# Two-layer hybrid network with attention, convolution, state-space branches and gated FFN

A Trainium2 kernel in Tile, and a series of changes to it. Each change is traced through the code, then its result is given.

The kernel runs `DEPTH` = 2 layers over 512 tokens of width 1024, with attention, convolution and state-space branches, gates and a feed-forward part. `fetch_chunk` streams weights by DMA, `item_steps` turns each item into a float32r `hi` and a remainder `lo`, and `mm3` multiplies them in three matmuls into PSUM banks of the tags `mm` and `aux`. The state-space branch keeps `b_c`, `uts` and rotation tables in weight-sized slots and works through four octets, while the feed-forward part runs `plain_tile` on `xg2` first and then `pair_tile`, a seven-product block scheme on `ops`. The build orders engines and queues by the accesses to each tile, and a tile whose tag has no free slot waits until every access to an earlier holder has ended.

## The inputs

The reference program's inputs, by name, type and shape:

~~~text
x: float32 [1, 512, 1024]
norm_mix: float32 [2, 1024]
w_in: float32 [2, 1024, 5888]
b_gate: float32 [2, 3072]
attn_sinks: float32 [2, 8]
w_attn_o: float32 [2, 512, 1024]
conv_w: float32 [2, 3, 512]
w_conv_o: float32 [2, 512, 1024]
ssm_a_re: float32 [2, 32, 64]
ssm_a_im: float32 [2, 32, 64]
ssm_b_re: float32 [2, 32, 64, 16]
ssm_b_im: float32 [2, 32, 64, 16]
ssm_c_re: float32 [2, 32, 16, 64]
ssm_c_im: float32 [2, 32, 16, 64]
ssm_d: float32 [2, 512]
ssm_log_dt: float32 [2, 32]
w_ssm_glu: float32 [2, 512, 512]
w_ssm_o: float32 [2, 512, 1024]
w_mix_o: float32 [2, 1024, 1024]
norm_ffn: float32 [2, 1024]
w_ffn_in: float32 [2, 1024, 5632]
w_ffn_out: float32 [2, 2816, 1024]
norm_final: float32 [1024]
~~~

## The kernel

This version passes the check below. Parts that the changes do not touch are left out, as marked.

~~~python
from contextlib import ExitStack
import numpy as np
import concourse.bass as bass
import concourse.tile as tile
from concourse import mybir
from concourse._compat import with_exitstack
F32 = mybir.dt.float32
F32R = mybir.dt.float32r
I32 = mybir.dt.int32
AF = mybir.ActivationFunctionType
ALU = mybir.AluOpType
PSUM = bass.MemoryType.PSUM
P = 128
D = 1024
S = 512
DEPTH = 2
KT = D // P
NH = 8
NKV = 2
HD = 64
NB = S // P
ROT = 16
HALF = ROT // 2
THETA = 500000.0
CW = 512
GRP = 16
NSTATE = 64
TJ = 4
NCK = S // TJ
FFN = 2816
EPS = 1e-6
SSM_AT = [
    (1, 2, 13, 15, 18, 22, 31),
    (14, 15, 17, 19, 22, 26, 32),
    (18, 19, 22, 24, 27, 30, 33),
    (23, 24, 27, 29, 31, 34, 35),
]
TAB_AT = [(0, 3), (20, 21)]
ATT_AT, ATT_LAG = (0, 1, 3, 5, 7), 4
FGROUPS = [(0, 6), (6, 12), (12, 18), (18, 22)]
NPLAIN = 6
FIRST = 2
NF = FFN // P
HS = S // 2
OFF_K, OFF_V, OFF_CB, OFF_CC, OFF_CX, OFF_U, OFF_G = 512, 640, 768, 1280, 1792, 2304, 2816
V_NM, V_NF, V_BG, V_CW, V_SD, V_SK, V_LEN = 0, 8, 16, 40, 52, 56, 64
V_FIN = DEPTH * V_LEN
V_ALL = V_FIN + 8
@with_exitstack
def hybrid_kernel(ctx, tc, xin, wst, wsp, vec, ssp, ssb, sbt, cst, out):
    nc = tc.nc
    V, A, T = nc.vector, nc.scalar, nc.tensor
    cp = ctx.enter_context(tc.tile_pool(name="cp", bufs=1))
    wp = ctx.enter_context(tc.tile_pool(name="wp", bufs=3))
    up = ctx.enter_context(tc.tile_pool(name="up", bufs=1))
    sp = ctx.enter_context(tc.tile_pool(name="sp", bufs=2))
    ps = ctx.enter_context(tc.tile_pool(name="ps", bufs=1, space=PSUM))
    dr = ctx.enter_context(tc.tile_pool(name="dr", bufs=1, space=bass.MemoryType.DRAM))
    NU2 = 58
    NHI, NLO, NRAW, NPART = 5, 5, 2, 5
    AHEAD, FETCHED = 48, 2
    def u2(shape, dt=F32, name="u2"):
        return up.tile(shape, dt, tag="u2", bufs=NU2, name=name)
    def mmps(shape, name):
        return ps.tile(shape, F32, tag="mm", bufs=4, name=name)
    def auxps(shape, name):
        return ps.tile(shape, F32, tag="aux", bufs=4, name=name)
    def small(shape, name, dt=F32, bufs=2):
        return sp.tile(shape, dt, tag=name, bufs=bufs, name=name)
    vecs = cp.tile([P, V_ALL], F32, name="vecs")
    csts = cp.tile([P, 4 * P + NB * ROT + 2 * GRP], F32, name="csts")
    mask = csts[:, 0 : 3 * P]
    ident = csts[:, 3 * P : 4 * P]
    rope = csts[:, 4 * P : 4 * P + NB * ROT].rearrange("p (n two e) -> p n two e", n=NB, two=2)
    same_h = csts[:, 4 * P + NB * ROT :].rearrange("p (g h) -> p g h", g=2)
    ones = cp.tile([P, P], F32, name="ones")
    nc.gpsimd.memset(ones, 1.0)
    A.activation(small([P, 1], "warm"), ones[:, 0:1], AF.Square)
    pwarm = mmps([P, P], "pwarm")
    for _ in range(9):
        T.matmul(pwarm, ones, ones, start=True, stop=True)
    items = []
    def plan(*sizes):
        for n in sizes:
            items.append((plan.chunks, n))
            plan.chunks += 1
    plan.chunks = 0
    pairs = 0
    for l in range(DEPTH):
        plan(*[1024] * 22)
        for b in range(3):
            plan(*([1024] * KT + [S] * 12 if b == 2 else [1024] * 2 + [S, 1024] * 6 + [S] * 2))
        plan(*[1024] * KT)
        for f0, f1 in FGROUPS:
            for f in range(f0, f1):
                if f < NPLAIN:
                    plan(1024, 1024)
                else:
                    items.append((pairs, None))
                    pairs += 1
            per = 8 // (f1 - f0)
            plan(*[per * (f1 - f0) * P] * (8 // per))
    plan(1024)
    ready = []
    loaded = [0]
    raws = []
    def wraw(name, dt=F32):
        return wp.tile([P, 1024], dt, tag="part", bufs=NPART, name=name)
    def whi(name="whi", dt=F32R):
        return wp.tile([P, 1024], dt, tag="whi", bufs=NHI, name=name)
    def wlo(name="wlo", dt=F32R):
        return wp.tile([P, 1024], dt, tag="wlo", bufs=NLO, name=name)
    def fetch_chunk(queue=nc.sync, parts=1):
        i, n = items[loaded[0]]
        loaded[0] += 1
        if n is None:
            r1, r2, h4 = wraw("r1"), wraw("r2"), u2([P, S], F32R, "h4")
            nc.gpsimd.dma_start(r2, wsp[i, :, 1024:2048])
            nc.gpsimd.dma_start(h4, wsp[i, :, 2048 : 2048 + S])
            nc.gpsimd.dma_start(r2, wsp[i, :, 2048:3072], accum_op=ALU.add)
            nc.gpsimd.dma_start(r1, wsp[i, :, 0:1024])
            raws.append((i, r1, r2, h4))
            return None
        raw = wp.tile([P, 1024], F32, tag="raw", bufs=NRAW, name="raw")
        n //= parts
        cuts = [slice(j * n, (j + 1) * n) for j in range(parts)]
        for c in cuts:
            dma = queue.dma_start(raw[:, c], wst[i, :, c])
        raws.append((raw, cuts))
        return dma
    def lo_of(lo, raw, hi):
        V.tensor_tensor(out=lo, in0=raw, in1=hi.bitcast(F32), op=ALU.subtract)
        return lo
    def rest_of(lo, hi, src):
        A.activation(lo, hi.bitcast(F32), AF.Copy, scale=-1.0)
        nc.gpsimd.dma_start(lo, src, accum_op=ALU.add)
        return lo
    fetched = [0]
    def item_steps():
        if not raws:
            fetch_chunk()
        got = raws.pop(0)
        while sum(1 + (len(x) > 3) for x in raws) < fetched[0] and loaded[0] < len(items):
            fetch_chunk()
        if len(got) == 2:
            raw, cuts = got
            hi, lo = whi(), wlo()
            for c in cuts:
                A.copy(hi[:, c], raw[:, c])
                yield
                lo_of(lo[:, c], raw[:, c], hi[:, c])
                yield
            ready.append((cuts[-1].stop * 3 // P, (hi, lo)))
            return
        i, r1, r2, h4 = got
        a, b = slice(0, S), slice(S, 2 * S)
        p4 = (h4, rest_of(u2([P, S], F32R, "l4"), h4, wsp[i, :, 2048 : 2048 + S]))
        yield
        h1 = whi("h1")
        A.copy(h1, r1)
        r3 = wraw("r3")
        V.tensor_tensor(out=r3[:, a], in0=r2[:, a], in1=r1[:, a], op=ALU.add)
        yield
        V.tensor_tensor(out=r3[:, b], in0=r3[:, a], in1=r1[:, b], op=ALU.add)
        yield
        h2 = whi("h2")
        A.copy(h2, r2)
        p1 = (h1, lo_of(wlo("l1"), r1, h1))
        yield
        h3 = whi("h3")
        A.copy(h3, r3)
        p2 = (h2, lo_of(wlo("l2"), r2, h2))
        yield
        p3 = (h3, lo_of(wlo("l3"), r3, h3))
        part = lambda p, c: (p[0][:, c], p[1][:, c])
        ready.append((44,
            dict(a11=part(p1, a), a12=part(p1, b), s1=part(p2, a), s3=part(p2, b),
                 s2=part(p3, a), s4=part(p3, b), a22=part(p4, a))
        ))
        yield
    def load_chunk():
        for _ in item_steps():
            pass
    feeding = []
    def feed(steps=1000):
        while steps and sum(n for n, _ in ready) < AHEAD and (feeding or raws or loaded[0] < len(items)):
            if not feeding:
                feeding.append(item_steps())
            if next(feeding[0], "end") == "end":
                feeding.pop()
            steps -= 1
    def take():
        while not ready:
            feed(1)
        return ready.pop(0)[1]
    def chunk():
        w = take()
        feed()
        return w
    def mm3(o, w, x, start, stop, more=False):
        (wh, wl), (xh, xl) = w, x
        for i, (a, b) in enumerate(((wh, xh), (wh, xl), (wl, xh))):
            T.matmul(o, a, b, start=start and i == 0, stop=stop and i == 2, skip_group_check=more)
    def gemm(o, w, kcols, xs):
        n = len(xs)
        for k in range(n):
            c = kcols(k)
            mm3(o, (w[0][:, c], w[1][:, c]), xs[k], k == 0, k == n - 1)
    def split(src, scale, shape=(P, S), hi=None, lo=None, on_v=False):
        if hi is None:
            hi, lo = u2(list(shape), F32R, "hi"), u2(list(shape), F32R, "lo")
        if scale is None:
            A.copy(hi, src)
            V.tensor_tensor(out=lo, in0=src, in1=hi.bitcast(F32), op=ALU.subtract)
        else:
            if on_v:
                V.tensor_scalar(out=hi, in0=src, scalar1=scale, scalar2=None, op0=ALU.mult)
            else:
                A.activation(hi, src, AF.Copy, scale=scale)
            V.scalar_tensor_tensor(
                out=lo, in0=src, scalar=scale, in1=hi.bitcast(F32), op0=ALU.mult, op1=ALU.subtract
            )
        return hi, lo
    def norm_accumulate(x, ssum, n=S):
        sq = u2([P, n], F32, "sq")
        A.activation(sq, x, AF.Square)
        if ssum is None:
            return sq
        V.tensor_tensor(out=ssum, in0=ssum, in1=sq, op=ALU.add)
        return ssum
    def norm_steps(ssum, got, n=NB, bank=auxps):
        pm = bank([P, n], "pm")
        parts = ssum if isinstance(ssum, list) else [ssum]
# ... lines 234 to 257 left out
        for i in range(n):
            T.transpose(pr[:, i * P : (i + 1) * P], y[:, i : i + 1].to_broadcast([P, P]), ident)
        got += [y, pr]
        yield
    def broadcast_of(pr, want_r2=False):
        rb = u2([P, S], F32, "rb")
        A.copy(rb, pr)
        r2 = None
        if want_r2:
            r2 = u2([P, S], F32, "r2")
            V.tensor_tensor(out=r2, in0=rb, in1=rb, op=ALU.mult)
        return rb, r2
    def vcol(l, base, i):
        return vecs[:, l * V_LEN + base + i : l * V_LEN + base + i + 1]
    def ts(out, in0, s1, s2, o0, o1=None):
        if s2 is None:
            V.tensor_scalar(out=out, in0=in0, scalar1=s1, scalar2=None, op0=o0)
        else:
            V.tensor_scalar(out=out, in0=in0, scalar1=s1, scalar2=s2, op0=o0, op1=o1)
        return out
    def tt(out, a, b, op):
        V.tensor_tensor(out=out, in0=a, in1=b, op=op)
        return out
    def stt(out, a, s, b, o0, o1):
        V.scalar_tensor_tensor(out=out, in0=a, scalar=s, in1=b, op0=o0, op1=o1)
        return out
    KC = lambda k: slice(k * P, (k + 1) * P)
    PARTS = [(g2, j) for g2 in range(2) for j in range(TJ)]
    def rows_of_part(g2, j):
        return slice((g2 * TJ + j) * GRP, (g2 * TJ + j + 1) * GRP)
    xt = [u2([P, S], F32, "x") for _ in range(KT)]
    fetch_chunk(nc.scalar, 2)
    for k in range(KT):
        nc.sync.dma_start(xt[k], xin[:, k])
        if k == 0:
            nc.sync.dma_start(vecs, vec)
        if k == 3:
            fetch_chunk()
    xg = []
    first = item_steps()
    with tc.manual_schedule(engines={mybir.EngineType.DVE, mybir.EngineType.Activation}):
        for k in range(KT):
            if k == 4:
                load_chunk()
                third = fetch_chunk()
            if k < 2:
                next(first)
# ... lines 305 to 307 left out
            if k == 1:
                next(first, None)
    with tc.issue_after(third.ins):
        nc.sync.dma_start(csts, cst)
    def u_products(ssum):
        pus, got = [auxps([P, S], "pu") for _ in range(4)], []
        norm = norm_steps(ssum, got, bank=mmps)
        for kk in range(4):
            w = chunk()
            for k2 in range(2):
                k = 2 * kk + k2
                for o in range(4):
                    c = slice(k2 * S + o * P, k2 * S + (o + 1) * P)
                    mm3(pus[o], (w[0][:, c], w[1][:, c]), xg[k], k == 0, k == KT - 1)
                if k == 5:
                    next(norm)
        return pus, norm, got
    b_cs = []
    def u_evacuated(pus, norm, got):
        b_cs.append(wraw("b_c").rearrange("p (i q h) -> p i q h", i=4, q=16))
        nc.sync.dma_start(b_cs[-1], ssb[:, len(b_cs) - 1])
        next(norm)
        rb, r2 = broadcast_of(got[1], True)
        uts = []
        for o in range(4):
            if o % 2 == 0:
                both = wraw("uts").rearrange("p (o q c) -> p o q c", o=2, q=4)
            u = u2([P, TJ, NCK], F32, "uperm")
            tt(
                u.rearrange("p j c -> p c j"), pus[o].rearrange("p (c j) -> p c j", j=TJ),
                rb.rearrange("p (c j) -> p c j", j=TJ), ALU.mult,
            )
            ut = both[:, o % 2]
            for g2, jr in PARTS:
                (nc.sync if o == 3 else nc.gpsimd).dma_start(ut[rows_of_part(g2, jr)], u[g2::2, TJ - 1 - jr])
            uts.append(ut)
        return uts, got[0], rb, r2
    def q_products(pq, ws, kks, ns):
        for kk in kks:
            for n in ns:
                for k in (2 * kk, 2 * kk + 1):
                    c = slice((k % 2) * S, (k % 2) * S + S)
                    mm3(
                        pq[n], [xg[k][i][:, n * P : (n + 1) * P] for i in range(2)],
                        [ws[kk][i][:, c] for i in range(2)], k == 0, k == KT - 1,
                    )
    def first_products(ssum):
        u = u_products(ssum)
        pq, ws = [mmps([P, S], "pqb") for _ in range(NB - 1)], [chunk()]
        q_products(pq, ws, [0], range(NB - 1))
        u = u_evacuated(*u)
        ws.append(chunk())
        q_products(pq, ws, [1], range(NB - 1))
        pq.append(mmps([P, S], "pqb"))
        q_products(pq, ws, [0, 1], [NB - 1])
        return u + ((pq, ws),)
    fetched[0] = FETCHED
    ssum = None
    for k in range(KT):
        ssum = norm_accumulate(xt[k], ssum)
    uts, rcol, rb, r2, qprod = first_products(ssum)
    NQ = 16
    LQ = DEPTH * NQ
    sspt = cp.tile([P, 3, LQ], F32, name="sspt")
    with tc.issue_after(third.ins):
        nc.sync.dma_start(sspt, ssp)
    hb = cp.tile([P, DEPTH, 24], F32, name="hb")
    sink8 = cp.tile([P, DEPTH, NH], F32, name="sink8")
# ... lines 376 to 379 left out
    def tiny(dt=F32, shape=(P, LQ)):
        _n[0] += 1
        return cp.tile(list(shape), dt, name=f"ssm_c{_n[0]}")
    def tmp(dt=F32, shape=(P, LQ)):
        return sp.tile(list(shape), dt, tag="ssm_tmp", bufs=8, name="ssm_tmp")
    MAGIC = 12582912.0
    def round_of(x, factor):
        k = tmp()
        ts(k, x, factor, MAGIC, ALU.mult, ALU.add)
        k2 = tmp()
        ts(k2, k, MAGIC, None, ALU.subtract)
        return k2
    def exp_of(x0):
# ... lines 393 to 402 left out
        ei = sp.tile([P, LQ], I32, tag="ssm_ei", bufs=1, name="ssm_ei")
# ... lines 404 to 420 left out
        def poly(n0):
            cs = [(-1) ** i / fact[2 * i + n0] for i in range(7)]
            p = ts(tmp(), h2, cs[6], None, ALU.mult)
            for i in range(5, 0, -1):
                p = stt(tmp(), p, cs[i], h2, ALU.add, ALU.mult)
            return p, cs[0]
# ... lines 427 to 431 left out
    def double_angle(c, s):
        s2 = stt(tiny(), s, 2.0, c, ALU.mult, ALU.mult)
        t = tt(tmp(), s, s, ALU.mult)
        c2 = ts(tiny(), t, -2.0, 1.0, ALU.mult, ALU.add)
        return c2, s2
# ... lines 437 to 440 left out
    pw = cp.tile([P, 2, TJ + 1, LQ], F32, name="pw")
# ... lines 442 to 445 left out
    for lo_, hi_, by in ((2, 3, 1), (3, 5, 2)):
# ... lines 447 to 450 left out
        t1 = sp.tile([P, 4, LQ], F32, tag="pw_t1", bufs=1, name="pw_t1")
        t2 = sp.tile([P, 4, LQ], F32, tag="pw_t2", bufs=1, name="pw_t2")
# ... lines 453 to 479 left out
    pf = cp.tile([P, 2, TJ, LQ], F32, name="pf")
    fb = [f.unsqueeze(1).to_broadcast([P, TJ, LQ]) for f in (f_re, f_im)]
    p1 = [pw[:, i, 1 : TJ + 1] for i in range(2)]
    t1 = sp.tile([P, TJ, LQ], F32, tag="pw_t1", bufs=1, name="pw_t1")
    t2 = sp.tile([P, TJ, LQ], F32, tag="pw_t2", bufs=1, name="pw_t2")
# ... lines 485 to 493 left out
    pfs = cp.tile([P, 2, P], F32, name="pfs")
    A.copy(pfs, pft)
    pfd = dr.tile([TJ, DEPTH, NQ, 2, 2, NSTATE], F32, name="pfd")
    nc.sync.dma_start(pfd.rearrange("j l q i g s -> (j l q) (i g s)"), pfs.rearrange("p i n -> p (i n)"))
    bd = cp.tile([P, 2, NQ, 2, GRP], F32, name="bd")
    nc.gpsimd.memset(bd, 0.0)
    kpad = cp.tile([P, 2, 2 * TJ - 1, GRP], F32, name="kpad")
    nc.gpsimd.memset(kpad, 0.0)
    def cplx(o_re, o_im, a, b, t1, t2):
        tt(t1, a[0], b[0], ALU.mult)
        tt(t2, a[1], b[1], ALU.mult)
        tt(o_re, t1, t2, ALU.subtract)
        tt(t1, a[0], b[1], ALU.mult)
        tt(t2, a[1], b[0], ALU.mult)
        tt(o_im, t1, t2, ALU.add)
    def cplx_apart(o, a, b, shape, neg_im=False):
        t = u2([P, 2] + shape[1:], F32, "apt")
        t1, t2 = t[:, 0], t[:, 1]
        for i in range(2):
            tt(t1, a[0], b[i], ALU.mult)
            tt(t2, a[1], b[1 - i], ALU.mult)
            for g2 in range(2):
                rows = slice(g2 * 64, g2 * 64 + 64)
                if i == 0:
                    tt(o[0][rows, :, g2], t1[rows], t2[rows], ALU.subtract)
                elif neg_im:
                    stt(o[1][rows, :, g2], t1[rows], -1.0, t2[rows], ALU.mult, ALU.subtract)
                else:
                    tt(o[1][rows, :, g2], t1[rows], t2[rows], ALU.add)
    def ssm_params(l, store):
        qs = slice(l * NQ, (l + 1) * NQ)
        b_c = b_cs[l]
        fb = [f[:, qs].unsqueeze(2).to_broadcast([P, NQ, GRP]) for f in (f_re, f_im)]
        cplx_apart([bd[:, 0], bd[:, 1]], [b_c[:, 0], b_c[:, 1]], fb, [P, NQ, GRP])
        store.append(b_c)
    def ssm_tables(l, half, store):
        nq = NQ // 2
        qs = slice(l * NQ + half * nq, l * NQ + (half + 1) * nq)
        tc_, tn_ = (wraw("tab").rearrange("p (q c) -> p q c", q=nq) for _ in range(2))
        store.append((tc_, tn_))
        V.memset(tc_[:, :, 0:1], 1.0)
        V.memset(tn_[:, :, 0:1], 0.0)
        c, s = cph[:, qs], sph[:, qs]
        n = 1
        while n < NCK:
            t1 = u2([P, nq, NCK // 2], F32, "tabt")[:, :, :n]
            t2 = u2([P, nq, NCK // 2], F32, "tabt")[:, :, :n]
            ang = [v.unsqueeze(2).to_broadcast([P, nq, n]) for v in (c, s)]
            cplx(tc_[:, :, n : 2 * n], tn_[:, :, n : 2 * n], [tc_[:, :, :n], tn_[:, :, :n]], ang, t1, t2)
            n *= 2
            if n < NCK:
                s2, c2, t = small([P, nq], "ph_s"), small([P, nq], "ph_c"), small([P, nq], "ph_t")
                stt(s2, s, 2.0, c, ALU.mult, ALU.mult)
                tt(t, s, s, ALU.mult)
                ts(c2, t, -2.0, 1.0, ALU.mult, ALU.add)
                c, s = c2, s2
            if n == NCK // 2:
                yield
        yield
    def ssm_octet(l, o, ut, store, yso):
        b_c = store[0]
        bt, pt = u2([P, 2, 4, NSTATE], F32, "bt"), u2([P, 4, 2, NSTATE], F32, "pt")
        nc.sync.dma_start(bt, sbt[:, l, :, 4 * o : 4 * o + 4])
        for g2, j in PARTS:
            nc.sync.dma_start(
                pt[rows_of_part(g2, j)],
                pfd[j, l, 4 * o : 4 * o + 4, :, g2].unsqueeze(0).to_broadcast([GRP, 4, 2, NSTATE]),
            )
        qs = slice(4 * o, 4 * o + 4)
        q0 = l * NQ + 4 * o
        shape = [P, 4, TJ, GRP]
        apart = [P, 4, 2, TJ, GRP]
        flat = lambda x, q: x[:, q].rearrange("p g j h -> p (g j h)")
        def powers(j0):
            return [
                pw[:, i, j0 : j0 + TJ, q0 : q0 + 4].rearrange("p j q -> p q j").unsqueeze(3).to_broadcast(shape)
                for i in range(2)
            ]
        cl = [u2(apart, F32, "cl") for _ in range(2)]
        vt = [u2([P, 4, 2, NSTATE], F32, "vt") for _ in range(2)]
        for t in cl + vt:
            nc.gpsimd.memset(t, 0.0)
        cplx_apart(
            cl, [b_c[:, 2 + i, qs].unsqueeze(2).to_broadcast(shape) for i in range(2)], powers(0), shape, neg_im=True
        )
        yield
        cplx_apart(vt, [bt[:, i] for i in range(2)], [pt[:, :, i] for i in range(2)], [P, 4, NSTATE])
        yield
        pk = auxps([P, 2, TJ, GRP], "pk")
        for i in range(2):
            for q in range(4):
                T.matmul(
                    pk.rearrange("p g j h -> p (g j h)")[32 * q : 32 * q + 32],
                    bd[:, i, 4 * o + q].rearrange("p g h -> p (g h)"), flat(cl[i], q), start=i == 0, stop=i == 1,
                )
        stt(kpad[:, :, TJ - 1], same_h, vcol(l, V_SD, o), pk[:, :, 0], ALU.mult, ALU.add)
        A.copy(kpad[:, :, TJ:], pk[:, :, 1:])
        kd = dr.tile([2, GRP, 4, 2, (2 * TJ - 1) * GRP], F32, tag="kd", bufs=2, name="kd")
        nc.gpsimd.dma_start(
            kd.rearrange("g h q e n -> q (g h) (e n)"), kpad.rearrange("p g j h -> p (g j h)")
        )
        mt = u2([P, 4, 2, TJ * GRP], F32, "mt")
        for g2, jr in PARTS:
            nc.gpsimd.dma_start(
                mt[rows_of_part(g2, jr)],
                kd[g2, :, :, :, jr * GRP : (jr + TJ) * GRP],
            )
        yield
        pv = [auxps([P, 4, NCK], "pvv") for _ in range(2)]
        for i in range(2):
            for q in range(4):
                T.matmul(pv[i][:, q], vt[i][:, q].rearrange("p g s -> p (g s)"), ut[:, q], start=True, stop=True)
        tab = store[1 + o // 2]
        qt = slice((o % 2) * 4, (o % 2) * 4 + 4)
        tcs = [tab[i][:, qt] for i in range(2)]
        s4 = lambda name: u2([P, 4, NCK], F32, name)
        rt, w, t1, t2 = s4("s_r"), s4("s_w"), s4("s_t"), s4("s_t")
        A.copy(rt, r4[:, q0 : q0 + 4].unsqueeze(2).to_broadcast([P, 4, NCK]))
        V.memset(rt[:, :, 0:1], 0.0)
        z = [s4("s_z"), s4("s_z")]
        f2 = lambda x: x.rearrange("p q c -> p (q c)")
        for i in range(2):
            tt(t1, pv[i], tcs[0], ALU.mult)
            tt(t2, pv[1 - i], tcs[1], ALU.mult)
            tt(w, t1, t2, ALU.subtract if i else ALU.add)
            V.tensor_tensor_scan(
                out=f2(z[i]), data0=f2(rt), data1=f2(w), initial=0.0, op0=ALU.mult, op1=ALU.add
# ... lines 621 to 623 left out
        yield
        py = auxps([P, 4, NCK], "py")
        yj = u2([P, 4, NCK], F32, "yj")
        for q in range(4):
            T.matmul(py[:, q], mt[:, q].rearrange("p g n -> p (g n)"), ut[:, q], start=True, stop=False)
            for i in range(2):
                T.matmul(
                    py[:, q, 1:NCK], flat(cl[i], q), xs[i][:, q, 0 : NCK - 1], start=False, stop=(i == 1),
                )
        A.copy(yj, py)
        yd = u2([P, S], F32, "yd")
        for g2, j in PARTS:
            nc.gpsimd.dma_start(yd[g2::2, j * NCK : (j + 1) * NCK], yj[rows_of_part(g2, j)])
        yield
        y2 = u2([P, S], F32, "y2")
        A.activation(y2, yd, AF.Square)
        ts(y2, y2, 0.044715, 1.0, ALU.mult, ALU.add)
        tt(y2, y2, yd, ALU.mult)
        A.activation(y2, y2, AF.Tanh, scale=float(np.sqrt(2.0 / np.pi)))
        stt(yd, y2, 1.0, yd, ALU.add, ALU.mult)
        yield
        yso[o] = (yd, split(yd, 0.5))
        yield
    def ssm_layer(l, uts, yso):
        store = []
# ... lines 649 to 673 left out
    def q_rows(n, pq):
        q = u2([P, NH, HD], F32, "qr")
        A.activation(q, pq.rearrange("p (h d) -> p h d", d=HD), AF.Copy, scale=rcol[:, n : n + 1])
        return turn(q, n, NH)
    def kv_rows(n, pkv, vs):
        k_ = u2([P, 2 * NKV, HD], F32, "kr")
        r = rcol[:, n : n + 1]
        kin = pkv[:, 0:P].rearrange("p (h d) -> p h d", d=HD)
        for dup in range(2):
            A.activation(k_.rearrange("p (h two) d -> p h two d", two=2)[:, :, dup], kin, AF.Copy, scale=r)
        A.activation(vs[:, n], pkv[:, P : 2 * P], AF.Copy, scale=r)
        return turn(k_, n, 2 * NKV)
    def attention(l, n, qkf, vs, kt, ot):
# ... lines 687 to 691 left out
        for j in range(NKV):
            T.transpose(pk[:, j], qkf[1][:, j * P : (j + 1) * P], ident)
        toks = slice(n * P, (n + 1) * P)
        ko = slice((n % 2) * P, (n % 2) * P + P)
        split(pk, None, hi=kt[0][:, :, ko], lo=kt[1][:, :, ko])
        keys = slice(0, P) if n == 0 else slice(0, 2 * P)
        msk = mask[:, (n % 2) * P : (n % 2) * P + 256]
        yield
        def scores(k):
# ... lines 701 to 703 left out
            for hp in range(2):
                for i, (a, b) in enumerate(((0, 0), (0, 1), (1, 0))):
                    for par in range(2):
                        rows = slice(64 * par, 64 * par + 64)
                        T.matmul(
                            pS[par][:, hp, keys], qt[a][rows, 2 * k + hp], kt[b][rows, k, keys],
# ... lines 710 to 734 left out
        def turned(st):
            pts = []
            for kb in range(1 if n == 0 else 2):
                pT = auxps([P, 4, P], "pT")
                for h in range(4):
                    T.transpose(pT[:, h], st[h // 2][:, h % 2, kb * P : (kb + 1) * P], ident)
                pt = u2([P, 4, P], F32, "pt")
                A.copy(pt, pT)
                pts.append(pt)
            return pts
        def values(k, pts):
            po = auxps([P, 2, P], "po")
            for kb, pt in enumerate(pts):
                v = vs[:, n if kb == n % 2 else n - 1, k * HD : (k + 1) * HD]
                for par in range(2):
                    T.matmul(
                        po[64 * par : 64 * par + 64], v, pt[:, 2 * par : 2 * par + 2],
                        start=kb == 0, stop=kb == len(pts) - 1,
                    )
            for j in range(2):
                split(po[:, j], None, hi=ot[2 * k + j][0][:, toks], lo=ot[2 * k + j][1][:, toks])
# ... lines 756 to 765 left out
    for l in range(DEPTH):
# ... lines 767 to 770 left out
        def aside():
            for g in list(side):
                if next(g, "end") == "end":
                    side.remove(g)
        def run(units):
            for _ in units:
                aside()
# ... lines 778 to 798 left out
        def attention_layer():
            for t in range(3 * ATT_LAG + ATT_AT[-1] + 1):
                for n in range(NB):
                    if t - ATT_LAG * n in ATT_AT:
                        next(blocks[n])
                yield
# ... lines 805 to 828 left out
        def gate(b, m):
            pg = mmps([P, S], "pg")
            gemm(pg, chunk(), KC, xg)
            g = u2([P, S], F32, "g")
            tt(g, pg, rb, ALU.mult)
            A.activation(g, g, AF.Tanh, scale=0.5, bias=hb[:, l, b * 8 + m : b * 8 + m + 1])
            return g
# ... lines 836 to 850 left out
        def branch_units(b, op):
            before = None
            for m in range(KT + 1):
                g = gate(b, m) if m < KT else None
                if before is not None:
                    project(b, m - 1, op, before)
                    yield
                before = g
        g2 = []
        def gate_units():
            for m in range(KT):
                g2.append(gate(2, m))
                yield
# ... lines 864 to 894 left out
        if not last_layer:
            xspill = dr.tile([P, KT, S], F32, name="xspill")
        xg, ssum = [], None
        ops = []
        def halves_steps():
            for j in range(KT // 2):
                h1, h2 = u2([P, S], F32, "h1"), u2([P, S], F32, "h2")
                for h, k in ((h1, j), (h2, j + KT // 2)):
                    stt(h, xres[k], vcol(l, V_NF, k), rb2, ALU.mult, ALU.mult)
                yield
                b11, b12, b21, b22 = h1[:, :HS], h1[:, HS:], h2[:, :HS], h2[:, HS:]
                t12, t34 = u2([P, 2, HS], F32, "t12"), u2([P, 2, HS], F32, "t34")
                tt(t12[:, 0], b11, b12, ALU.subtract)
                stt(t12[:, 1], t12[:, 0], -1.0, b22, ALU.mult, ALU.subtract)
                tt(t34[:, 0], b22, b12, ALU.subtract)
                stt(t34[:, 1], t12[:, 1], -1.0, b21, ALU.mult, ALU.subtract)
                yield
                first = u2([P, 2, HS], F32R, "b11")
                A.copy(first[:, 0], b11)
                tt(first[:, 1], b11, first[:, 0].bitcast(F32), ALU.subtract)
                parts = []
                for t in (h2.rearrange("p (a c) -> p a c", a=2), t12, t34):
                    hi, lo = split(t, None, shape=(P, 2, HS))
                    parts += [(hi[:, i], lo[:, i]) for i in range(2)]
                    yield
                b21_, b22_, t1, t2, t3, t4 = parts
                ops.append(dict(b11=(first[:, 0], first[:, 1]), b21=b21_, b22=b22_, t1=t1, t2=t2, t3=t3, t4=t4))
                yield
        def hidden(ga, ub, hid):
            tt(ga, ga, ub, ALU.mult)
            hid.append(split(ga, None))
        def plain_tile(f, hid):
            pg, pu = mmps([P, S], "pfg"), mmps([P, S], "pfu")
            for p_ in (pg, pu):
                w = chunk()
                gemm(p_, w, KC, xg2)
                if f == 0:
                    next(norm2)
# ... lines 933 to 939 left out
            tt(ub, pu, r, ALU.mult)
            hidden(ga, ub, hid)
            yield
        def pair_tile(hid, beside):
            w = take()
            pb, pc, pd = mmps([P, HS], "pb"), mmps([P, HS], "pc"), auxps([P, 2, HS], "pd")
            ga, ub = u2([P, 2, HS], F32, "ga"), u2([P, 2, HS], F32, "ub")
            def product(o, a, b, start=True):
                n = len(ops)
                for k in range(n):
                    c = KC(k)
                    mm3(o, (w[a][0][:, c], w[a][1][:, c]), ops[k][b], start and k == 0, k == n - 1, more=not start)
                for g in list(beside):
                    if next(g, "end") == "end":
                        beside.remove(g)
                feed(2)
# ... lines 956 to 966 left out
            def evacuated():
                flat = lambda x: x.rearrange("p a c -> p (a c)")
                tt(ga, ga, pd, ALU.add)
                A.activation(ga, ga, AF.Silu)
                yield
                stt(ub, pb.unsqueeze(1).to_broadcast([P, 2, HS]), -1.0, ub, ALU.mult, ALU.subtract)
                yield
                hidden(flat(ga), flat(ub), hid)
                yield
            return evacuated()
        nonlocal_rb = []
        beside = []
        for gi, (f0, f1) in enumerate(FGROUPS):
            hid = []
            for f in range(f0, f1):
                if f < NPLAIN:
                    for _ in plain_tile(f, hid):
                        if f == 0 and nonlocal_rb:
                            rb2 = nonlocal_rb[0]
                            prep = halves_steps()
                        elif f > 0:
                            for _ in range(2):
                                next(prep, None)
                    continue
                if f == NPLAIN:
                    for _ in prep:
                        pass
                ev = pair_tile(hid, beside)
                for g in beside:
                    for _ in g:
                        pass
                beside = [ev]
            for g in beside:
                for _ in g:
                    pass
            beside = []
            nk = f1 - f0
            last = gi == len(FGROUPS) - 1
            per = 8 // nk
            wos = []
            begun = {}
            def ffn_products(m, toks, ks):
                if ks.start == 0:
                    begun[m] = mmps([P, toks.stop - toks.start], "pfo")
                j, w = m % per * nk, wos[m // per]
                for k in ks:
                    c = KC(j + k)
                    mm3(begun[m], (w[0][:, c], w[1][:, c]), [v[:, toks] for v in hid[k]], k == 0, k == nk - 1)
            def ffn_out(m, toks, ssum):
                if m not in begun:
                    ffn_products(m, toks, range(nk))
                px = begun.pop(m)
                xm = xres[m][:, toks]
                tt(xm, xm, px, ALU.add)
                if not last:
                    return None
                if not last_layer:
                    nc.sync.dma_start(xspill[:, m], xm)
                    xg.append(split(xm, vcol(l + 1, V_NM, m)))
                if last_layer and toks.start and m == 0:
                    return [ssum, norm_accumulate(xm, None, toks.stop - toks.start)]
                return norm_accumulate(xm, ssum, toks.stop - toks.start)
            if not (last and last_layer):
                for ks in (range(nk - 1), range(nk - 1, nk)):
                    for m in range(FIRST):
                        if ks.start == 0 and m % per == 0:
                            wos.append(chunk())
                        ffn_products(m, slice(0, S), ks)
                for m in range(KT):
                    if m >= FIRST and m % per == 0:
                        wos.append(chunk())
                    ssum = ffn_out(m, slice(0, S), ssum)
                continue
            halves = [slice(0, S // 2), slice(S // 2, S)]
            rs_ = [[], []]
            for m in range(KT):
                if m % per == 0:
                    wos.append(chunk())
                ssum = ffn_out(m, halves[0], ssum)
            def outputs(toks, r, on_v):
                pr = r[1]
                rb = u2([P, S // 2], F32, "rbo")
                A.copy(rb, pr)
                for m in list(range(2 * on_v, KT, 2)) + list(range(0, 2 * on_v, 2)):
                    y = u2([P, 2, S // 2], F32, "yout")
                    for j in range(2):
                        g = vecs[:, V_FIN + m + j : V_FIN + m + j + 1]
                        if m < 2 * on_v:
                            stt(y[:, j], xres[m + j][:, toks], g, pr, ALU.mult, ALU.mult)
                        else:
                            A.activation(y[:, j], xres[m + j][:, toks], AF.Copy, scale=g)
                            nc.gpsimd.tensor_tensor(out=y[:, j], in0=y[:, j], in1=rb, op=ALU.mult)
                    nc.sync.dma_start(out[:, m : m + 2, toks], y)
            norm0 = norm_steps(ssum, rs_[0], NB // 2)
            ssum = None
            for m in range(KT - 1, -1, -1):
                if m == per - 1:
                    wos[0] = chunk()
                ssum = ffn_out(m, halves[1], ssum)
                if m in (KT - 1, KT - 4):
# ... lines 1067 to 1071 left out
def _perm():
    o = np.arange(4)[:, None, None]
    h = np.arange(GRP)[None, :, None]
    g = np.arange(8)[None, None, :]
    return ((8 * o + g) * GRP + h).reshape(-1)
def _pkc(w, c0, c1):
    k = w.shape[0] // P
    return w[:, c0:c1].reshape(k, P, c1 - c0).transpose(1, 0, 2).reshape(P, -1)
def _tiles(i, l, f):
    w = i["w_ffn_in"][l]
    return [_pkc(w, c + f * P, c + (f + 1) * P) for c in (0, FFN)]
def _pairs(i):
    st = np.zeros((DEPTH * (NF - NPLAIN), P, 3072), np.float32)
    for n in range(st.shape[0]):
        g, u = _tiles(i, n // (NF - NPLAIN), NPLAIN + n % (NF - NPLAIN))
        (a11, a12), (a21, a22) = ((w[:, :S], w[:, S:]) for w in (g, u))
        st[n] = np.concatenate([a11, a12, a21, a11, a22, a21], 1)
    return st
def _weights(i):
    pm = _perm()
    chunks = []
    for l in range(DEPTH):
# ... lines 1094 to 1106 left out
        for b in (1, 0, 2):
            gates = [_pkc(w, OFF_G + b * D + m * P, OFF_G + b * D + (m + 1) * P) for m in range(KT)]
            outp = [_pkc(outs[b], m * P, (m + 1) * P) for m in range(KT)]
            if b == 2:
                chunks += gates + [_pkc(wg, m * P, (m + 1) * P) for m in range(4)] + outp
            else:
                chunks.append(gates[0])
                for m in range(KT - 1):
# ... lines 1115 to 1131 left out
def _layout(i):
# ... lines 1133 to 1172 left out
    same = np.tile(np.eye(2 * GRP, dtype=np.float32), (4, 1))
    a["cst"] = np.concatenate([mask, np.eye(P, dtype=np.float32), rope, same], 1)
    return a
def kernel(**inputs):
# ... lines 1177 to 1180 left out
    args = [
        nc.dram_tensor(n, arrays[n].shape, F32, kind="ExternalInput").ap()
        for n in ("xin", "wst", "wsp", "vec", "ssp", "ssb", "sbt", "cst")
    ]
    args.append(nc.dram_tensor("out", (P, KT, S), F32, kind="ExternalOutput").ap())
# ... lines 1186 to 1191 left out
~~~

## The check

Each version is built for the chip and then run in the instruction-level simulator with its race detector on. The run must end, and the outputs must be finite and agree with the reference within bounds. A version can fail by a data race (a PSUM bank conflict among them), a semaphore race, a deadlock, NaN or inf, wrong values, a read of memory that it has not written, or a refusal by the build. The simulator fills memory that was never written with NaN and refuses most reads of bytes that still belong to an earlier tile. Tile gives a tile its slot at its first write; tiles of one tag take their slots in the order in which the code first writes them, while other ready work may be reordered; a deadlock over slots is found when the kernel is built.

## Change 1, to the kernel above

This one passes the check and is taken as given; some later changes start from it.

~~~diff
--- before.py
+++ after.py
@@ -38,8 +38,7 @@
 TAB_AT = [(0, 3), (20, 21)]
 ATT_AT, ATT_LAG = (0, 1, 3, 5, 7), 4
 FGROUPS = [(0, 6), (6, 12), (12, 18), (18, 22)]
-NPLAIN = 6
-FIRST = 2
+NPLAIN = 5
 NF = FFN // P
 HS = S // 2
 OFF_K, OFF_V, OFF_CB, OFF_CC, OFF_CX, OFF_U, OFF_G = 512, 640, 768, 1280, 1792, 2304, 2816
@@ -152,6 +151,13 @@
                 yield
             ready.append((cuts[-1].stop * 3 // P, (hi, lo)))
             return
+        if len(got) == 3:
+            i, n, hi = got
+            lo = wlo()
+            rest_of(lo[:, :n], hi[:, :n], wst[i, :, :n])
+            ready.append((n * 3 // P, (hi, lo)))
+            yield
+            return
         i, r1, r2, h4 = got
         a, b = slice(0, S), slice(S, 2 * S)
         p4 = (h4, rest_of(u2([P, S], F32R, "l4"), h4, wsp[i, :, 2048 : 2048 + S]))
@@ -322,10 +328,7 @@
                 if k == 5:
                     next(norm)
         return pus, norm, got
-    b_cs = []
     def u_evacuated(pus, norm, got):
-        b_cs.append(wraw("b_c").rearrange("p (i q h) -> p i q h", i=4, q=16))
-        nc.sync.dma_start(b_cs[-1], ssb[:, len(b_cs) - 1])
         next(norm)
         rb, r2 = broadcast_of(got[1], True)
         uts = []
@@ -339,7 +342,7 @@
             )
             ut = both[:, o % 2]
             for g2, jr in PARTS:
-                (nc.sync if o == 3 else nc.gpsimd).dma_start(ut[rows_of_part(g2, jr)], u[g2::2, TJ - 1 - jr])
+                nc.sync.dma_start(ut[rows_of_part(g2, jr)], u[g2::2, TJ - 1 - jr])
             uts.append(ut)
         return uts, got[0], rb, r2
     def q_products(pq, ws, kks, ns):
@@ -522,7 +525,9 @@
                     tt(o[1][rows, :, g2], t1[rows], t2[rows], ALU.add)
     def ssm_params(l, store):
         qs = slice(l * NQ, (l + 1) * NQ)
-        b_c = b_cs[l]
+        b_c = wraw("b_c").rearrange("p (i q h) -> p i q h", i=4, q=NQ)
+        with tc.issue_after(third.ins):
+            nc.sync.dma_start(b_c, ssb[:, l])
         fb = [f[:, qs].unsqueeze(2).to_broadcast([P, NQ, GRP]) for f in (f_re, f_im)]
         cplx_apart([bd[:, 0], bd[:, 1]], [b_c[:, 0], b_c[:, 1]], fb, [P, NQ, GRP])
         store.append(b_c)
@@ -589,12 +594,12 @@
         stt(kpad[:, :, TJ - 1], same_h, vcol(l, V_SD, o), pk[:, :, 0], ALU.mult, ALU.add)
         A.copy(kpad[:, :, TJ:], pk[:, :, 1:])
         kd = dr.tile([2, GRP, 4, 2, (2 * TJ - 1) * GRP], F32, tag="kd", bufs=2, name="kd")
-        nc.gpsimd.dma_start(
+        nc.sync.dma_start(
             kd.rearrange("g h q e n -> q (g h) (e n)"), kpad.rearrange("p g j h -> p (g j h)")
         )
         mt = u2([P, 4, 2, TJ * GRP], F32, "mt")
         for g2, jr in PARTS:
-            nc.gpsimd.dma_start(
+            nc.sync.dma_start(
                 mt[rows_of_part(g2, jr)],
                 kd[g2, :, :, :, jr * GRP : (jr + TJ) * GRP],
             )
@@ -633,7 +638,7 @@
         A.copy(yj, py)
         yd = u2([P, S], F32, "yd")
         for g2, j in PARTS:
-            nc.gpsimd.dma_start(yd[g2::2, j * NCK : (j + 1) * NCK], yj[rows_of_part(g2, j)])
+            nc.sync.dma_start(yd[g2::2, j * NCK : (j + 1) * NCK], yj[rows_of_part(g2, j)])
         yield
         y2 = u2([P, S], F32, "y2")
         A.activation(y2, yd, AF.Square)
@@ -985,7 +990,7 @@
                             rb2 = nonlocal_rb[0]
                             prep = halves_steps()
                         elif f > 0:
-                            for _ in range(2):
+                            for _ in range(3):
                                 next(prep, None)
                     continue
                 if f == NPLAIN:
@@ -1004,18 +1009,13 @@
             last = gi == len(FGROUPS) - 1
             per = 8 // nk
             wos = []
-            begun = {}
-            def ffn_products(m, toks, ks):
-                if ks.start == 0:
-                    begun[m] = mmps([P, toks.stop - toks.start], "pfo")
-                j, w = m % per * nk, wos[m // per]
-                for k in ks:
-                    c = KC(j + k)
-                    mm3(begun[m], (w[0][:, c], w[1][:, c]), [v[:, toks] for v in hid[k]], k == 0, k == nk - 1)
             def ffn_out(m, toks, ssum):
-                if m not in begun:
-                    ffn_products(m, toks, range(nk))
-                px = begun.pop(m)
+                px = mmps([P, toks.stop - toks.start], "pfo")
+                j = m % per * nk
+                gemm(
+                    px, wos[m // per], lambda k: slice((j + k) * P, (j + k + 1) * P),
+                    [[v[i][:, toks] for i in range(2)] for v in hid],
+                )
                 xm = xres[m][:, toks]
                 tt(xm, xm, px, ALU.add)
                 if not last:
@@ -1027,13 +1027,8 @@
                     return [ssum, norm_accumulate(xm, None, toks.stop - toks.start)]
                 return norm_accumulate(xm, ssum, toks.stop - toks.start)
             if not (last and last_layer):
-                for ks in (range(nk - 1), range(nk - 1, nk)):
-                    for m in range(FIRST):
-                        if ks.start == 0 and m % per == 0:
-                            wos.append(chunk())
-                        ffn_products(m, slice(0, S), ks)
                 for m in range(KT):
-                    if m >= FIRST and m % per == 0:
+                    if m % per == 0:
                         wos.append(chunk())
                     ssum = ffn_out(m, slice(0, S), ssum)
                 continue
~~~

## Change 2, on top of change 1

~~~diff
--- before.py
+++ after.py
@@ -55,9 +55,9 @@
     sp = ctx.enter_context(tc.tile_pool(name="sp", bufs=2))
     ps = ctx.enter_context(tc.tile_pool(name="ps", bufs=1, space=PSUM))
     dr = ctx.enter_context(tc.tile_pool(name="dr", bufs=1, space=bass.MemoryType.DRAM))
-    NU2 = 58
-    NHI, NLO, NRAW, NPART = 5, 5, 2, 5
-    AHEAD, FETCHED = 48, 2
+    NU2 = 60
+    NHI, NLO, NRAW = 7, 5, 4
+    EARLY, AHEAD, FETCHED = 6, 48, 2
     def u2(shape, dt=F32, name="u2"):
         return up.tile(shape, dt, tag="u2", bufs=NU2, name=name)
     def mmps(shape, name):
@@ -103,8 +103,8 @@
     ready = []
     loaded = [0]
     raws = []
-    def wraw(name, dt=F32):
-        return wp.tile([P, 1024], dt, tag="part", bufs=NPART, name=name)
+    def wraw(name="raw", dt=F32):
+        return wp.tile([P, 1024], dt, tag="raw", bufs=NRAW, name=name)
     def whi(name="whi", dt=F32R):
         return wp.tile([P, 1024], dt, tag="whi", bufs=NHI, name=name)
     def wlo(name="wlo", dt=F32R):
@@ -114,13 +114,18 @@
         loaded[0] += 1
         if n is None:
             r1, r2, h4 = wraw("r1"), wraw("r2"), u2([P, S], F32R, "h4")
-            nc.gpsimd.dma_start(r2, wsp[i, :, 1024:2048])
+            nc.sync.dma_start(r2, wsp[i, :, 1024:2048])
             nc.gpsimd.dma_start(h4, wsp[i, :, 2048 : 2048 + S])
             nc.gpsimd.dma_start(r2, wsp[i, :, 2048:3072], accum_op=ALU.add)
-            nc.gpsimd.dma_start(r1, wsp[i, :, 0:1024])
+            nc.sync.dma_start(r1, wsp[i, :, 0:1024])
             raws.append((i, r1, r2, h4))
             return None
-        raw = wp.tile([P, 1024], F32, tag="raw", bufs=NRAW, name="raw")
+        if loaded[0] > EARLY:
+            hi = whi()
+            nc.gpsimd.dma_start(hi[:, :n], wst[i, :, :n])
+            raws.append((i, n, hi))
+            return None
+        raw = wraw()
         n //= parts
         cuts = [slice(j * n, (j + 1) * n) for j in range(parts)]
         for c in cuts:
@@ -328,7 +333,10 @@
                 if k == 5:
                     next(norm)
         return pus, norm, got
+    b_cs = []
     def u_evacuated(pus, norm, got):
+        b_cs.append(wraw("b_c").rearrange("p (i q h) -> p i q h", i=4, q=16))
+        nc.sync.dma_start(b_cs[-1], ssb[:, len(b_cs) - 1])
         next(norm)
         rb, r2 = broadcast_of(got[1], True)
         uts = []
@@ -525,9 +533,7 @@
                     tt(o[1][rows, :, g2], t1[rows], t2[rows], ALU.add)
     def ssm_params(l, store):
         qs = slice(l * NQ, (l + 1) * NQ)
-        b_c = wraw("b_c").rearrange("p (i q h) -> p i q h", i=4, q=NQ)
-        with tc.issue_after(third.ins):
-            nc.sync.dma_start(b_c, ssb[:, l])
+        b_c = b_cs[l]
         fb = [f[:, qs].unsqueeze(2).to_broadcast([P, NQ, GRP]) for f in (f_re, f_im)]
         cplx_apart([bd[:, 0], bd[:, 1]], [b_c[:, 0], b_c[:, 1]], fb, [P, NQ, GRP])
         store.append(b_c)
@@ -577,7 +583,7 @@
         cl = [u2(apart, F32, "cl") for _ in range(2)]
         vt = [u2([P, 4, 2, NSTATE], F32, "vt") for _ in range(2)]
         for t in cl + vt:
-            nc.gpsimd.memset(t, 0.0)
+            V.memset(t, 0.0)
         cplx_apart(
             cl, [b_c[:, 2 + i, qs].unsqueeze(2).to_broadcast(shape) for i in range(2)], powers(0), shape, neg_im=True
         )
~~~

The change merges `part` and `raw` into one four-slot tag, loads later chunks straight into `whi` tiles by gpsimd DMA, resizes pools, and loads `b_c` in `u_evacuated`. Two things are to be checked: whether `rest_of` leaves in `lo` the remainder of the chunk loaded into `hi`, and whether four `raw` slots cover `b_c`, `uts`, the tables and the pair tiles live together.

`fetch_chunk` sends `wst[i, :, :n]` into `hi[:, :n]`, an F32R tile. The Trainium skill (DMA: Bandwidth & Descriptors) says such a transfer casts, which only the gpsimd queue does, and that queue is used. `rest_of` writes minus `hi` into `lo`, then the `accum_op=ALU.add` DMA adds the same columns of `wst`. Both write `lo`, so they are ordered, and the remainder is right.

`u_evacuated` writes `b_c` and two `uts` tiles: three of `NRAW` = 4 slots. `ssm_tables` takes the fourth for `tc_`; `V.memset(tn_[:, :, 0:1], 0.0)` needs a fifth. `TAB_AT` starts at 0, before any `SSM_AT` step. `tt(t2, a[1], b[1], ALU.mult)` reads `tn_`, so that `u2` tile is never written, and every octet's `cl` and `mt` wait behind it.

`b_c` is freed after octet 3's `cl`, `uts` after `py` products that read `mt`, `tc_` after the octets. No slot returns: deadlock. A pair beside its successor also needs five slots, but comes later in the code.

Verdict: it deadlocks.

Result: the version deadlocked.

~~~text
DeadlockException: Deadlock detected!
Tile tab_680 (needed by I-682, InstMemset from kernel.py::546) is waiting for a slot of tag 'raw' of pool 'wp' (bufs=4); all of that tag's slots are held by b_c_361, tab_679, uts_372, uts_393.
Tile ph_s_719 (needed by I-722, InstTensorScalarPtr from kernel.py::293) is waiting for a slot of tag 'ph_s' (without tag= or offset=, a tile's tag is its name) of pool 'sp' (bufs=2); all of that tag's slots are held by ph_s_691, ph_s_705.
Tile ph_c_720 (needed by I-724, InstTensorScalarPtr from kernel.py::287) is waiting for a slot of tag 'ph_c' (without tag= or offset=, a tile's tag is its name) of pool 'sp' (bufs=2); all of that tag's slots are held by ph_c_692, ph_c_706.
[cut]
~~~

## Change 3, on top of change 1

~~~diff
--- before.py
+++ after.py
@@ -56,8 +56,8 @@
     ps = ctx.enter_context(tc.tile_pool(name="ps", bufs=1, space=PSUM))
     dr = ctx.enter_context(tc.tile_pool(name="dr", bufs=1, space=bass.MemoryType.DRAM))
     NU2 = 58
-    NHI, NLO, NRAW, NPART = 5, 5, 2, 5
-    AHEAD, FETCHED = 48, 2
+    NHI, NLO, NRAW = 8, 4, 5
+    EARLY, AHEAD, FETCHED = 6, 48, 2
     def u2(shape, dt=F32, name="u2"):
         return up.tile(shape, dt, tag="u2", bufs=NU2, name=name)
     def mmps(shape, name):
@@ -103,8 +103,8 @@
     ready = []
     loaded = [0]
     raws = []
-    def wraw(name, dt=F32):
-        return wp.tile([P, 1024], dt, tag="part", bufs=NPART, name=name)
+    def wraw(name="raw", dt=F32):
+        return wp.tile([P, 1024], dt, tag="raw", bufs=NRAW, name=name)
     def whi(name="whi", dt=F32R):
         return wp.tile([P, 1024], dt, tag="whi", bufs=NHI, name=name)
     def wlo(name="wlo", dt=F32R):
@@ -114,13 +114,18 @@
         loaded[0] += 1
         if n is None:
             r1, r2, h4 = wraw("r1"), wraw("r2"), u2([P, S], F32R, "h4")
-            nc.gpsimd.dma_start(r2, wsp[i, :, 1024:2048])
+            nc.sync.dma_start(r2, wsp[i, :, 1024:2048])
             nc.gpsimd.dma_start(h4, wsp[i, :, 2048 : 2048 + S])
             nc.gpsimd.dma_start(r2, wsp[i, :, 2048:3072], accum_op=ALU.add)
-            nc.gpsimd.dma_start(r1, wsp[i, :, 0:1024])
+            nc.sync.dma_start(r1, wsp[i, :, 0:1024])
             raws.append((i, r1, r2, h4))
             return None
-        raw = wp.tile([P, 1024], F32, tag="raw", bufs=NRAW, name="raw")
+        if loaded[0] > EARLY:
+            hi = whi()
+            nc.gpsimd.dma_start(hi[:, :n], wst[i, :, :n])
+            raws.append((i, n, hi))
+            return None
+        raw = wraw()
         n //= parts
         cuts = [slice(j * n, (j + 1) * n) for j in range(parts)]
         for c in cuts:
@@ -328,7 +333,10 @@
                 if k == 5:
                     next(norm)
         return pus, norm, got
+    b_cs = []
     def u_evacuated(pus, norm, got):
+        b_cs.append(wraw("b_c").rearrange("p (i q h) -> p i q h", i=4, q=16))
+        nc.sync.dma_start(b_cs[-1], ssb[:, len(b_cs) - 1])
         next(norm)
         rb, r2 = broadcast_of(got[1], True)
         uts = []
@@ -525,9 +533,7 @@
                     tt(o[1][rows, :, g2], t1[rows], t2[rows], ALU.add)
     def ssm_params(l, store):
         qs = slice(l * NQ, (l + 1) * NQ)
-        b_c = wraw("b_c").rearrange("p (i q h) -> p i q h", i=4, q=NQ)
-        with tc.issue_after(third.ins):
-            nc.sync.dma_start(b_c, ssb[:, l])
+        b_c = b_cs[l]
         fb = [f[:, qs].unsqueeze(2).to_broadcast([P, NQ, GRP]) for f in (f_re, f_im)]
         cplx_apart([bd[:, 0], bd[:, 1]], [b_c[:, 0], b_c[:, 1]], fb, [P, NQ, GRP])
         store.append(b_c)
@@ -577,7 +583,7 @@
         cl = [u2(apart, F32, "cl") for _ in range(2)]
         vt = [u2([P, 4, 2, NSTATE], F32, "vt") for _ in range(2)]
         for t in cl + vt:
-            nc.gpsimd.memset(t, 0.0)
+            V.memset(t, 0.0)
         cplx_apart(
             cl, [b_c[:, 2 + i, qs].unsqueeze(2).to_broadcast(shape) for i in range(2)], powers(0), shape, neg_im=True
         )
@@ -990,7 +996,7 @@
                             rb2 = nonlocal_rb[0]
                             prep = halves_steps()
                         elif f > 0:
-                            for _ in range(3):
+                            for _ in range(2):
                                 next(prep, None)
                     continue
                 if f == NPLAIN:
~~~

The change merges `part` and `raw` into one five-slot tag, loads later chunks straight into eight `whi` slots, cuts `wlo` to four, and loads `b_c` in `u_evacuated`. Two things are to be checked: whether five `raw` slots cover `b_c`, `uts` and tables, and a pair beside its prefetched successor, and whether four `wlo` slots let each waiting write follow a release.

`u_evacuated` writes `b_c` and the `uts` tiles of `o` 0 and 2; `ssm_tables` adds `tc_` and `tn_`. That is five tiles for `NRAW` = 5. `TAB_AT` puts the second tables at 20, after the fourth steps of octets 0 and 1 (15 and 19 in `SSM_AT`), which read `store[1 + o // 2]`, so they inherit the first tables' slots. Later a popped pair holds `r1`, `r2` and `r3`. A pair entry counts 2 against `FETCHED` = 2, so one successor is fetched with `r1` and `r2`: five again.

A chunk writes one `wlo` tile and a pair three, `l1` to `l3`, so no item needs more than `NLO` = 4. Items are converted in order, and nothing claims this tag at fetch time. Hence a waiting write finds its slots held by its own item or by earlier ones. When a previous pair holds three and `l1` the fourth, `l2` waits for that pair's matmuls, which read nothing of the waiting item. They end, three slots return, and every wait is met.

Verdict: it passes the check.

Result: the version passed the check.

## Change 4, on top of change 3

~~~diff
--- before.py
+++ after.py
@@ -55,8 +55,8 @@
     sp = ctx.enter_context(tc.tile_pool(name="sp", bufs=2))
     ps = ctx.enter_context(tc.tile_pool(name="ps", bufs=1, space=PSUM))
     dr = ctx.enter_context(tc.tile_pool(name="dr", bufs=1, space=bass.MemoryType.DRAM))
-    NU2 = 58
-    NHI, NLO, NRAW = 8, 4, 5
+    NU2 = 60
+    NHI, NLO, NRAW = 6, 5, 5
     EARLY, AHEAD, FETCHED = 6, 48, 2
     def u2(shape, dt=F32, name="u2"):
         return up.tile(shape, dt, tag="u2", bufs=NU2, name=name)
@@ -333,10 +333,7 @@
                 if k == 5:
                     next(norm)
         return pus, norm, got
-    b_cs = []
     def u_evacuated(pus, norm, got):
-        b_cs.append(wraw("b_c").rearrange("p (i q h) -> p i q h", i=4, q=16))
-        nc.sync.dma_start(b_cs[-1], ssb[:, len(b_cs) - 1])
         next(norm)
         rb, r2 = broadcast_of(got[1], True)
         uts = []
@@ -350,7 +347,7 @@
             )
             ut = both[:, o % 2]
             for g2, jr in PARTS:
-                nc.sync.dma_start(ut[rows_of_part(g2, jr)], u[g2::2, TJ - 1 - jr])
+                (nc.sync if o == 3 else nc.gpsimd).dma_start(ut[rows_of_part(g2, jr)], u[g2::2, TJ - 1 - jr])
             uts.append(ut)
         return uts, got[0], rb, r2
     def q_products(pq, ws, kks, ns):
@@ -533,7 +530,9 @@
                     tt(o[1][rows, :, g2], t1[rows], t2[rows], ALU.add)
     def ssm_params(l, store):
         qs = slice(l * NQ, (l + 1) * NQ)
-        b_c = b_cs[l]
+        b_c = wraw("b_c").rearrange("p (i q h) -> p i q h", i=4, q=NQ)
+        with tc.issue_after(third.ins):
+            nc.sync.dma_start(b_c, ssb[:, l])
         fb = [f[:, qs].unsqueeze(2).to_broadcast([P, NQ, GRP]) for f in (f_re, f_im)]
         cplx_apart([bd[:, 0], bd[:, 1]], [b_c[:, 0], b_c[:, 1]], fb, [P, NQ, GRP])
         store.append(b_c)
@@ -583,7 +582,7 @@
         cl = [u2(apart, F32, "cl") for _ in range(2)]
         vt = [u2([P, 4, 2, NSTATE], F32, "vt") for _ in range(2)]
         for t in cl + vt:
-            V.memset(t, 0.0)
+            nc.gpsimd.memset(t, 0.0)
         cplx_apart(
             cl, [b_c[:, 2 + i, qs].unsqueeze(2).to_broadcast(shape) for i in range(2)], powers(0), shape, neg_im=True
         )
@@ -996,7 +995,7 @@
                             rb2 = nonlocal_rb[0]
                             prep = halves_steps()
                         elif f > 0:
-                            for _ in range(2):
+                            for _ in range(3):
                                 next(prep, None)
                     continue
                 if f == NPLAIN:
~~~

The change resizes `u2`, `whi` and `wlo`, loads `b_c` in `ssm_params`, moves most `ut` DMAs and the `cl`/`vt` memsets to gpsimd, and advances `prep` three steps. Two things are to be checked: whether six `whi` slots, claimed by prefetched chunks before a pair's `h1` to `h3`, always get released, and whether `raw` slots suffice with `b_c` written after `uts`.

`fetch_chunk` claims a `whi` tile when it loads a chunk, so claims can run ahead of conversion. In the `while sum(1 + (len(x) > 3) for x in raws) < fetched[0]` loop a chunk entry counts 1, a pair 2, and `FETCHED` is 2, so at most two chunk entries wait in `raws`. These two tiles stay held until after the popped pair. Of `NHI` = 6 four slots remain, and `h1`, `h2`, `h3` need three. Whatever else sits in those four belongs to earlier items, whose matmuls need nothing from this pair, so they finish and release.

`u_evacuated` now writes two `uts` tiles, `ssm_params` writes `b_c` third, and `tc_` and `tn_` make five, equal to `NRAW`. The second tables are due at 20 in `TAB_AT`; octets 0 and 1 use the first ones in their fourth steps, 15 and 19 in `SSM_AT`, so two slots come back. The `r1` to `r3` tiles belong to the feed-forward part and are freed by their conversions before the next layer's `uts`. Both places hold.

Verdict: it passes the check.

Result: the version passed the check.

## Change 5, on top of change 3

~~~diff
--- before.py
+++ after.py
@@ -55,8 +55,8 @@
     sp = ctx.enter_context(tc.tile_pool(name="sp", bufs=2))
     ps = ctx.enter_context(tc.tile_pool(name="ps", bufs=1, space=PSUM))
     dr = ctx.enter_context(tc.tile_pool(name="dr", bufs=1, space=bass.MemoryType.DRAM))
-    NU2 = 58
-    NHI, NLO, NRAW = 8, 4, 5
+    NU2 = 60
+    NHI, NLO, NRAW = 6, 5, 5
     EARLY, AHEAD, FETCHED = 6, 48, 2
     def u2(shape, dt=F32, name="u2"):
         return up.tile(shape, dt, tag="u2", bufs=NU2, name=name)
@@ -333,10 +333,7 @@
                 if k == 5:
                     next(norm)
         return pus, norm, got
-    b_cs = []
     def u_evacuated(pus, norm, got):
-        b_cs.append(wraw("b_c").rearrange("p (i q h) -> p i q h", i=4, q=16))
-        nc.sync.dma_start(b_cs[-1], ssb[:, len(b_cs) - 1])
         next(norm)
         rb, r2 = broadcast_of(got[1], True)
         uts = []
@@ -533,7 +530,9 @@
                     tt(o[1][rows, :, g2], t1[rows], t2[rows], ALU.add)
     def ssm_params(l, store):
         qs = slice(l * NQ, (l + 1) * NQ)
-        b_c = b_cs[l]
+        b_c = wraw("b_c").rearrange("p (i q h) -> p i q h", i=4, q=NQ)
+        with tc.issue_after(third.ins):
+            nc.sync.dma_start(b_c, ssb[:, l])
         fb = [f[:, qs].unsqueeze(2).to_broadcast([P, NQ, GRP]) for f in (f_re, f_im)]
         cplx_apart([bd[:, 0], bd[:, 1]], [b_c[:, 0], b_c[:, 1]], fb, [P, NQ, GRP])
         store.append(b_c)
@@ -583,7 +582,7 @@
         cl = [u2(apart, F32, "cl") for _ in range(2)]
         vt = [u2([P, 4, 2, NSTATE], F32, "vt") for _ in range(2)]
         for t in cl + vt:
-            V.memset(t, 0.0)
+            nc.gpsimd.memset(t, 0.0)
         cplx_apart(
             cl, [b_c[:, 2 + i, qs].unsqueeze(2).to_broadcast(shape) for i in range(2)], powers(0), shape, neg_im=True
         )
@@ -605,7 +604,7 @@
         )
         mt = u2([P, 4, 2, TJ * GRP], F32, "mt")
         for g2, jr in PARTS:
-            nc.sync.dma_start(
+            nc.gpsimd.dma_start(
                 mt[rows_of_part(g2, jr)],
                 kd[g2, :, :, :, jr * GRP : (jr + TJ) * GRP],
             )
@@ -996,7 +995,7 @@
                             rb2 = nonlocal_rb[0]
                             prep = halves_steps()
                         elif f > 0:
-                            for _ in range(2):
+                            for _ in range(3):
                                 next(prep, None)
                     continue
                 if f == NPLAIN:
~~~

The change resizes `u2`, `whi` and `wlo`, loads `b_c` in `ssm_params`, moves the `mt` DMAs and `cl`/`vt` memsets to gpsimd, and advances `prep` three steps. Two things are to be checked: whether gpsimd reads of `kd` into `mt` wait for the sync write of `kd`, and whether six `whi` slots let prefetched chunks and a pair's `h1` to `h3` all be placed.

`kd` is a DRAM tile with `bufs=2`. One `nc.sync.dma_start` fills it from `kpad`: 128 × 224 = 28672 values, the same as 2 × 16 × 4 × 2 × 112. Eight `nc.gpsimd.dma_start` calls read `kd[g2, :, :, :, jr * GRP : (jr + TJ) * GRP]`, up to column 112. The Trainium skill (DMA: Bandwidth & Descriptors) says that a DMA reading what an earlier one wrote must wait for that one's completion semaphore, whatever the queue. Writer and readers name one tracked tile, so the build puts that wait before each read.

A chunk's `whi` tile is claimed at its fetch. With `FETCHED` = 2 and a chunk entry counting 1, `raws` holds at most two such tiles while a pair is converted. Six less two leaves four slots for the pair's three, `h1` to `h3`. Any other holder is an earlier item, released by matmuls that read nothing of the pair, so all three are placed.

Verdict: it passes the check.

Result: the version passed the check.

## Change 6, on top of change 3

~~~diff
--- before.py
+++ after.py
@@ -55,8 +55,8 @@
     sp = ctx.enter_context(tc.tile_pool(name="sp", bufs=2))
     ps = ctx.enter_context(tc.tile_pool(name="ps", bufs=1, space=PSUM))
     dr = ctx.enter_context(tc.tile_pool(name="dr", bufs=1, space=bass.MemoryType.DRAM))
-    NU2 = 58
-    NHI, NLO, NRAW = 8, 4, 5
+    NU2 = 60
+    NHI, NLO, NRAW = 6, 5, 5
     EARLY, AHEAD, FETCHED = 6, 48, 2
     def u2(shape, dt=F32, name="u2"):
         return up.tile(shape, dt, tag="u2", bufs=NU2, name=name)
@@ -333,10 +333,7 @@
                 if k == 5:
                     next(norm)
         return pus, norm, got
-    b_cs = []
     def u_evacuated(pus, norm, got):
-        b_cs.append(wraw("b_c").rearrange("p (i q h) -> p i q h", i=4, q=16))
-        nc.sync.dma_start(b_cs[-1], ssb[:, len(b_cs) - 1])
         next(norm)
         rb, r2 = broadcast_of(got[1], True)
         uts = []
@@ -533,7 +530,9 @@
                     tt(o[1][rows, :, g2], t1[rows], t2[rows], ALU.add)
     def ssm_params(l, store):
         qs = slice(l * NQ, (l + 1) * NQ)
-        b_c = b_cs[l]
+        b_c = wraw("b_c").rearrange("p (i q h) -> p i q h", i=4, q=NQ)
+        with tc.issue_after(third.ins):
+            nc.sync.dma_start(b_c, ssb[:, l])
         fb = [f[:, qs].unsqueeze(2).to_broadcast([P, NQ, GRP]) for f in (f_re, f_im)]
         cplx_apart([bd[:, 0], bd[:, 1]], [b_c[:, 0], b_c[:, 1]], fb, [P, NQ, GRP])
         store.append(b_c)
@@ -583,7 +582,7 @@
         cl = [u2(apart, F32, "cl") for _ in range(2)]
         vt = [u2([P, 4, 2, NSTATE], F32, "vt") for _ in range(2)]
         for t in cl + vt:
-            V.memset(t, 0.0)
+            nc.gpsimd.memset(t, 0.0)
         cplx_apart(
             cl, [b_c[:, 2 + i, qs].unsqueeze(2).to_broadcast(shape) for i in range(2)], powers(0), shape, neg_im=True
         )
@@ -996,7 +995,7 @@
                             rb2 = nonlocal_rb[0]
                             prep = halves_steps()
                         elif f > 0:
-                            for _ in range(2):
+                            for _ in range(3):
                                 next(prep, None)
                     continue
                 if f == NPLAIN:
~~~

The change gives `u2` two more slots and `wlo` one, takes two from `whi`, loads `b_c` in `ssm_params`, moves the `cl`/`vt` memsets to gpsimd, and advances `prep` three steps. Two things are to be checked: whether `raw` slots suffice with `b_c` written after `uts`, and whether six `whi` slots let prefetched chunks and a pair's `h1` to `h3` all be placed.

The `raw` tag has `NRAW` = 5 slots. In code order `u_evacuated` writes the `uts` tiles of `o` 0 and 2, `ssm_params` writes `b_c`, and `ssm_tables` writes `tc_` and `tn_`. The fifth write takes the fifth slot. The two tables of the second half come at 20 in `TAB_AT`. The first tables serve octets 0 and 1 through `store[1 + o // 2]`, in the steps that `SSM_AT` places at 15 and 19, so their two slots are free by then in code order. `b_c` is loaded before its first reader, `cplx_apart` on `bd`, which waits for the sync DMA.

For `whi`, only a chunk claims a slot at fetch; a pair claims none until it writes `h1`. The prefetch loop stops once the entries count `FETCHED` = 2, so no more than two chunks stand ahead of the pair with a slot each. Six minus two leaves four, and the pair needs three. A previous pair's three tiles are released by its own products, which depend on nothing that waits here. Every tile gets its slot.

Verdict: it passes the check.

Result: the version passed the check.
